# Sum of squares for the FFN norms shared between Pool and DVE, with earlier squares on ACT, and a reordered final down-projection on PE

A Trainium2 kernel in raw Bass, reviewed for correctness before it was run.

## The reference

~~~python
import jax, jax.numpy as jnp
from jax import lax
import numpy as np
D_MODEL = 1024
BATCH = 1
SEQ = 1024
DEPTH = 2
CHUNK = 64
Q_BLOCK = 2 * CHUNK
N_MIXERS = 2
CONV_WIDTH = 3
MIX_WIDTH = D_MODEL
SB_HEADS = 16
SB_HEAD_DIM = MIX_WIDTH // SB_HEADS
N_MEM = 256
MEM_HEADS = 4
MEM_HEAD_DIM = 128
MEM_WIDTH = MEM_HEADS * MEM_HEAD_DIM
IN_WIDTH = 3 * MIX_WIDTH + MEM_WIDTH
OUT_WIDTH = MIX_WIDTH + MEM_WIDTH
D_FF = -(-(8 * D_MODEL) // (3 * 256)) * 256
N_CONV_LAYERS = (DEPTH + N_MIXERS - 1) // N_MIXERS
EPS = 1e-6
kernel_name = "hybrid_shortconv_stickbreaking_memxattn"
def rmsnorm(x, g):
    xf = x.astype(jnp.float32)
    y = xf * lax.rsqrt(jnp.mean(xf * xf, axis=-1, keepdims=True) + EPS)
    return (y * g.astype(jnp.float32)).astype(x.dtype)
def short_conv_mixer(b_gate, c_gate, u, w_conv):
    y = c_gate * u
    y = lax.conv_general_dilated(
        y, w_conv[:, None, :].astype(y.dtype),
        window_strides=(1,),
        padding=[(CONV_WIDTH - 1, 0)],
        dimension_numbers=("NWC", "WIO", "NWC"),
        feature_group_count=y.shape[-1])
    return b_gate * y
def stick_breaking_attention(q, k, v):
    b, h, s, dh = q.shape
    n_blk = s // Q_BLOCK
    scale = dh ** -0.5
    kf = k.astype(jnp.float32)
    vf = v.astype(jnp.float32)
    q_blocks = q.astype(jnp.float32).reshape(b, h, n_blk, Q_BLOCK, dh).transpose(2, 0, 1, 3, 4)
    key_pos = jnp.arange(s)
    def block(args):
        qb, t0 = args
        t = t0 + jnp.arange(Q_BLOCK)
        mask = key_pos[None, :] < t[:, None]
        z = jnp.einsum("bhqd,bhkd->bhqk", qb, kf) * scale
        log_keep = jnp.where(mask, jax.nn.log_sigmoid(-z), 0.0)
        later = lax.cumsum(log_keep, axis=3, reverse=True) - log_keep
        log_a = jax.nn.log_sigmoid(z) + later
        a = jnp.where(mask, jnp.exp(log_a), 0.0)
        return jnp.einsum("bhqk,bhkd->bhqd", a, vf)
    out = lax.map(block, (q_blocks, jnp.arange(n_blk) * Q_BLOCK))
    return out.transpose(1, 2, 0, 3, 4).reshape(b, h, s, dh).astype(q.dtype)
def memory_cross_attention(q, mem_kv, g_q, g_k):
    b, s, _ = q.shape
    m = mem_kv.shape[1]
    k, v = jnp.split(mem_kv, 2, axis=-1)
    qh = rmsnorm(q.reshape(b, s, MEM_HEADS, MEM_HEAD_DIM), g_q)
    kh = rmsnorm(k.reshape(b, m, MEM_HEADS, MEM_HEAD_DIM), g_k)
    vh = v.reshape(b, m, MEM_HEADS, MEM_HEAD_DIM)
    scores = jnp.einsum("bshd,bmhd->bhsm", qh, kh).astype(jnp.float32) * (MEM_HEAD_DIM ** -0.5)
    p = jax.nn.softmax(scores, axis=-1).astype(vh.dtype)
    o = jnp.einsum("bhsm,bmhd->bshd", p, vh)
    return o.reshape(b, s, MEM_WIDTH)
def setup_inputs(seed: int = 0) -> dict:
    key = jax.random.key(seed)
    ks = jax.random.split(key, 13)
    f32 = jnp.float32
    x = jax.random.normal(ks[0], (BATCH, SEQ, D_MODEL), f32)
    mem = jax.random.normal(ks[1], (BATCH, N_MEM, D_MODEL), f32)
    w_in = jax.random.normal(ks[2], (DEPTH, D_MODEL, IN_WIDTH), f32) * D_MODEL ** -0.5
    w_out = jax.random.normal(ks[3], (DEPTH, OUT_WIDTH, D_MODEL), f32) * OUT_WIDTH ** -0.5
    w_mem_kv = jax.random.normal(ks[4], (DEPTH, D_MODEL, 2 * MEM_WIDTH), f32) * D_MODEL ** -0.5
    w_conv = jax.random.normal(ks[5], (N_CONV_LAYERS, CONV_WIDTH, MIX_WIDTH), f32) * CONV_WIDTH ** -0.5
    w_ffn_in = jax.random.normal(ks[6], (DEPTH, D_MODEL, 2 * D_FF), f32) * D_MODEL ** -0.5
    w_ffn_out = jax.random.normal(ks[7], (DEPTH, D_FF, D_MODEL), f32) * D_FF ** -0.5
    g_mix = 1.0 + 0.02 * jax.random.normal(ks[8], (DEPTH, D_MODEL), f32)
    g_mem = 1.0 + 0.02 * jax.random.normal(ks[9], (DEPTH, D_MODEL), f32)
    g_ffn = 1.0 + 0.02 * jax.random.normal(ks[10], (DEPTH, D_MODEL), f32)
    g_q = 1.0 + 0.02 * jax.random.normal(ks[11], (DEPTH, MEM_HEAD_DIM), f32)
    g_k = 1.0 + 0.02 * jax.random.normal(ks[12], (DEPTH, MEM_HEAD_DIM), f32)
    return {"x": x, "mem": mem, "w_in": w_in, "w_out": w_out, "w_mem_kv": w_mem_kv,
            "w_conv": w_conv, "w_ffn_in": w_ffn_in, "w_ffn_out": w_ffn_out,
            "g_mix": g_mix, "g_mem": g_mem, "g_ffn": g_ffn, "g_q": g_q, "g_k": g_k}
def reference(x, mem, w_in, w_out, w_mem_kv, w_conv, w_ffn_in, w_ffn_out,
              g_mix, g_mem, g_ffn, g_q, g_k):
    b, s, _ = x.shape
    for i in range(DEPTH):
        h = rmsnorm(x, g_mix[i])
        proj = h @ w_in[i]
        p0, p1, p2 = jnp.split(proj[..., :3 * MIX_WIDTH], 3, axis=-1)
        q_mem = proj[..., 3 * MIX_WIDTH:]
        if i % N_MIXERS == 0:
            mixed = short_conv_mixer(p0, p1, p2, w_conv[i // N_MIXERS])
        else:
            def heads(t):
                return t.reshape(b, s, SB_HEADS, SB_HEAD_DIM).transpose(0, 2, 1, 3)
            o = stick_breaking_attention(heads(p0), heads(p1), heads(p2))
            mixed = o.transpose(0, 2, 1, 3).reshape(b, s, MIX_WIDTH)
        mem_kv = rmsnorm(mem, g_mem[i]) @ w_mem_kv[i]
        mem_out = memory_cross_attention(q_mem, mem_kv, g_q[i], g_k[i])
        x = x + jnp.concatenate([mixed, mem_out], axis=-1) @ w_out[i]
        h = rmsnorm(x, g_ffn[i])
        gate, up = jnp.split(h @ w_ffn_in[i], 2, axis=-1)
        x = x + (jax.nn.silu(gate) * up) @ w_ffn_out[i]
    return x
_drawn_inputs = setup_inputs
def setup_inputs(seed=0):
    import zlib
    import numpy as np
    out = dict(_drawn_inputs(seed))
    spreads = {}
    factors = {'g_mem': 8.0, 'g_ffn': 3.366, 'g_q': 8.0, 'g_k': 8.0}
    for name, (base, spread) in spreads.items():
        noise = np.random.default_rng([zlib.crc32(name.encode()), seed]).standard_normal(out[name].shape)
        drawn = base * np.exp(spread * noise) if base else spread * noise
        out[name] = __import__('jax').numpy.asarray(drawn.astype(out[name].dtype))
    for name, factor in factors.items():
        out[name] = (out[name] * factor).astype(out[name].dtype)
    return out
~~~

## The kernel before

This version passed the check below.

Parts that the change does not touch are left out, as marked.

~~~python
from contextlib import ExitStack
import numpy as np
import concourse.bass as bass
from concourse import mybir
F32 = mybir.dt.float32
F32R = mybir.dt.float32r
ALU = mybir.AluOpType
ACT = mybir.ActivationFunctionType
AX_X = mybir.AxisListType.X
P = 128
SEQ, DM, LAYERS = 1024, 1024, 2
KB = DM // P
HALF = 512
NMEM, MHEADS = 256, 4
SHEAD = 64
FF = 2816
FBLK = FF // P
FGROUPS = FBLK // 2
EPS = 1e-6
UCOLS = KB * P
WSLOTS = 3
MASKED = -1.0e30
A_UNITS = 2 * MHEADS
B_UNITS = MHEADS
C_UNITS = 3 * KB
E_UNITS = 3 * (KB // 2)
F_UNITS = 6 * FGROUPS
LAYER_UNITS = B_UNITS + C_UNITS + E_UNITS + F_UNITS
UNITS = LAYERS * (A_UNITS + LAYER_UNITS)
# ... lines 30 to 51 left out
def trunk(nc, xT, memT, wpack, vectors, out):
# ... lines 53 to 68 left out
    with ExitStack() as ctx:
        arena_bytes = (nc.sbuf_usable_end - nc.sbuf_base) // 32 * 32 - 32
        arena = ctx.enter_context(nc.sbuf_tensor("arena", [P, arena_bytes // 4], F32))
# ... lines 72 to 80 left out
        def sem(name):
            return ctx.enter_context(nc.semaphore(name))
# ... lines 83 to 88 left out
        R = place("R", [P, SEQ], F32)
# ... lines 90 to 112 left out
        Z = cursor[0]
# ... lines 114 to 139 left out
        ME = Z + 48 * K1 + 32
# ... lines 141 to 167 left out
        ps = ctx.enter_context(nc.psum_tensor("ps", [P, 8, HALF], F32))
        def banks(b, n=2):
            return ps[:, b:b + n, :].rearrange("p a c -> p (a c)")
        d_kv = nc.dram_tensor("d_kv", (LAYERS, 4, P, MHEADS * NMEM), F32R, kind="Internal").ap()
        d_me = nc.dram_tensor("d_me", (P, MHEADS, SEQ), F32, kind="Internal").ap()
        d_mix = nc.dram_tensor("d_mix", (KB - 1, P, SEQ), F32, kind="Internal").ap()
        d_x = nc.dram_tensor("d_x", (P, KB, SEQ), F32, kind="Internal").ap()
# ... lines 175 to 269 left out
        def x_visit(nu, m, h):
            if nu in (1, 3):
                return base["E", nu // 2][2] + 2 * m + h
            return base["end", 0][2] - 2 * KB + 2 * m + h
        def split_order(nu):
            if nu % 2 == 0:
                return [(m, h) for m in range(KB) for h in range(2)]
# ... lines 277 to 280 left out
        def head_place(hh, par):
            rows = slice(0, SHEAD), slice(SHEAD, P)
            return (1 + par if hh else 0), rows[hh], rows[1 - hh]
        CHUNKS_BEFORE = [sum(j % 4 + 1 for j in range(it)) for it in range(9)]
        ITEMS, ROWS, CHUNKS = 8, 16, CHUNKS_BEFORE[8]
        FILL = [(3, 3), (2, 2, 2), (4, 1, 1, 1), (0, 2, 1, 1, 1), (3, 3), (2, 2, 2), (4, 2, 1, 1), (0, 4, 0, 0, 0)]
        assert sum(map(sum, FILL)) == 6 * KB
        ENDS = {}
        steps = 0
        for it, counts in enumerate(FILL):
            for place_, n in enumerate(counts):
                for piece in range(6):
                    if steps < KB * (piece + 1) <= steps + n:
                        ENDS[it, place_] = piece
                steps += n
        assert len(ENDS) == 6
        ln = slice(0, HALF), slice(HALF, SEQ)
        mix_order = [(m, h) for h in range(2) for m in range(KB - 1)] + [(KB - 1, h) for h in range(2)]
        BATCHES = 4 * MHEADS
        @block.sync
        def _(sp):
            for name, src in vectors:
                dst = {"gain": gain, "taps": taps, "g_heads": g_heads}[name]
                sp.dma_start(dst[:], src).then_inc(consts_in, 16)
            for s in range(WSLOTS):
                sp.dma_start(raw[:, s, :], wpack[s]).then_inc(raw_landed[s], 16)
                if s == 0:
                    for h in range(2):
                        sp.dma_start(mem[:, 4 * h:4 * h + 4, :], memT[:, 4 * h:4 * h + 4, :]).then_inc(mem_in[h], 16)
            with sp.Fori(1, UNITS // WSLOTS) as i:
                for s in range(WSLOTS):
                    sp.wait_ge(w_lo_ready, i * WSLOTS + (s + 1 - WSLOTS))
                    sp.dma_start(raw[:, s, :], wpack[bass.ds(i * WSLOTS + s, 1)].rearrange("a p c -> (a p) c")
                                 ).then_inc(raw_landed[s], 16)
            v_end = base["end", LAYERS - 1][2] - 2 * KB
# ... lines 316 to 320 left out
        def _(pool):
# ... lines 322 to 325 left out
            pool.wait_ge(ident_steps, 2)
            pool.affine_select(out=ident[:], in_=ident[:], compare_op=ALU.not_equal, fill=1.0, base=0,
                               pattern=[[-1, P]], channel_multiplier=1).then_inc(ident_steps, 1)
            pool.affine_select(out=mask_f[:], in_=mask_f[:], compare_op=ALU.is_ge,
                               fill=0.0, base=0, pattern=[[1, 2 * P]], channel_multiplier=-1
                               ).then_inc(ident_steps, 1)
            pool.wait_ge(w_hi_ready, 3)
            for h in range(2):
                pool.dma_start(x[:, :, ln[h]], xT[:, :, ln[h]]).then_inc(x_in, 16)
            def add_squares(nu, m):
                for h in range(2):
                    n = 2 * KB * nu + 2 * m + h
                    pool.wait_ge(sq_ready, n + 1)
                    if m > 0:
                        pool.wait_ge(acc_added, n - 1)
                        pool.tensor_tensor(R[:, ln[h]], R[:, ln[h]], squares[min(nu, 1)][:, h, :], ALU.add
                                           ).then_inc(acc_added, 1)
                    else:
                        pool.tensor_copy(R[:, ln[h]], squares[min(nu, 1)][:, h, :]).then_inc(acc_added, 1)
            for i in range(LAYERS):
                for m in range(MHEADS * i, MHEADS * (i + 1)):
                    add_squares(0, m)
                pool.wait_ge(ka_lo_ready, i + 1)
                pool.wait_ge(evacuated, base["A", i][2] + A_UNITS)
                for n, t in enumerate((ka_hi, ka_lo)):
                    pool.dma_start(d_kv[i, n], t[:]).then_inc(kv_stored, 16)
                for n, t in enumerate((va_hi, va_lo)):
                    pool.dma_start(d_kv[i, 2 + n], t[:].rearrange("p a c -> p (a c)")).then_inc(kv_stored, 16)
                pool.wait_ge(kv_stored, 64 * (i + 1))
            for i in range(LAYERS):
                if i > 0:
                    for m in range(KB):
                        add_squares(2 * i, m)
                    pool.wait_ge(evacuated, base["end", i - 1][2])
                for n, t in enumerate((k_hi, k_lo)):
                    pool.dma_start(t[:], d_kv[i, n]).then_inc(kv_loaded, 16)
                for n, t in enumerate((v_hi, v_lo)):
                    pool.dma_start(t[:].rearrange("p a c -> p (a c)"), d_kv[i, 2 + n]).then_inc(kv_loaded, 16)
                if i % 2 == 1:
                    pool.wait_ge(xg_lo_ready, 2 * KB * (2 * i + 1))
                    pool.wait_ge(acc_added, 2 * KB * (2 * i + 1))
                    pool.dma_start(d_x, x[:]).then_inc(x_spilled, 16)
                    for h in range(MHEADS):
# ... lines 369 to 376 left out
                    def pair(hp, last):
                        for it in range(ITEMS):
                            if not (last and it == ITEMS - 1):
                                for r in range(1 if last else 2):
                                    weigh(hp * ROWS + (2 * (it + 1) + r), (it + 1) % 2, r, (it + 1) % 4)
                            if not last:
                                rows = slice(it // 4 * SHEAD, (it // 4 + 1) * SHEAD)
                                toks = slice(it % 4 * 2 * P, (it % 4 + 1) * 2 * P)
                                pool.wait_ge(o_sum_ready, hp * ITEMS + (it + 1))
                                pool.dma_start(d_mix[bass.ds(hp, 1), rows, toks].rearrange("a p c -> (a p) c"),
                                               o_sum[rows, it % 2, :]).then_inc(so_stored[it % 2], 16)
                            elif it == 1:
                                for p in range(2):
                                    pool.wait_ge(so_stored[p], 16 * ITEMS // 2 * (KB - 1))
                                pool.wait_ge(w_used, base["E", i][0])
                                pool.dma_start(mx[:, 0:KB - 1, :], d_mix.rearrange("b p c -> p b c")
                                               ).then_inc(mx_loaded, 16)
                    for r in range(2):
                        weigh(r, 0, r, 0)
                    with pool.Fori(0, KB - 1) as hp:
                        pair(hp, False)
                    pair(KB - 1, True)
        @block.scalar
        def _(act):
            def prep(u, more=0, rounds=0):
                s = u % WSLOTS
                if u >= UNITS:
                    return
                act.wait_ge(raw_landed[s], rounds * 16 + (u // WSLOTS + 1) * 16)
                if u >= WSLOTS:
                    act.wait_ge(w_used, more + (u - WSLOTS + 1))
                act.activation(w_hi[:, s, :], raw[:, s, :], ACT.Copy).then_inc(w_hi_ready, 1)
            def split(nu, m, h):
                i, g = nu // 2, 2 * (nu % 2)
                if nu == 0:
                    act.wait_ge(x_in, 32)
                elif nu == 2:
                    act.wait_ge(evacuated, base["end", 0][2] - 2 * KB + 2 * m + h + 1)
                else:
                    act.wait_ge(w_used, base["F", i][0] - 1)
                    act.wait_ge(evacuated, base["E", i][2] + 2 * m + h + 1)
                act.activation(xg_hi[:, m, ln[h]], x[:, m, ln[h]], ACT.Copy, scale=gain[:, g, i, m:m + 1]
                               ).then_inc(xg_hi_ready, 1)
            def square(nu, m):
                for h in range(2):
                    n = 2 * KB * nu + 2 * m + h
                    if n >= 2:
                        act.wait_ge(acc_added, n - 1)
                    act.activation(squares[min(nu, 1)][:, h, :], x[:, m, ln[h]], ACT.Square).then_inc(sq_ready, 1)
            def norm_root(nu):
                act.wait_ge(stat_full, nu + 1)
# ... lines 428 to 484 left out
            for i in range(LAYERS):
# ... lines 486 to 557 left out
                else:
# ... lines 559 to 586 left out
                    def pair(hp, par, last, first=False):
                        for it in range(ITEMS):
# ... lines 589 to 594 left out
                            if not last and it in (0, 3, 7):
                                prep(u0 + 5 + (it + 1) // 4, hp * 3, hp)
                            if not last and it in (4, 5):
                                project(hp + 1, 1 - par, it - 2)
                            for c in range(2, t + 1):
                                chunk(hp, it, c, first)
                                if it == ITEMS - 1 and not last:
                                    project(hp + 1, 1 - par, 4 + c)
                            rows = slice(hh * SHEAD, (hh + 1) * SHEAD)
                            act.wait_ge(pv_done, hp * CHUNKS + CHUNKS_BEFORE[it + 1])
                            if not (first and it == 0):
                                act.wait_ge(o_sum_ready, hp * ITEMS + it)
                            act.activation(o_low[rows, :], ps[SHEAD:P, 6, 0:2 * P], ACT.Copy
                                           ).then_inc(o_low_ready, 1)
                            if not last and it in (1, 2):
                                project(hp + 1, 1 - par, it - 1)
                    for piece in range(4):
# ... lines 612 to 638 left out
                    if m == KB - 1:
                        if i % 2 == 0:
                            act.wait_ge(conv_step, 5 * KB + 1)
                        else:
                            act.wait_ge(o_sum_ready, ITEMS * KB)
                    act.activation(xg_hi[:, m, ln[h]], source[:, m, ln[h]], ACT.Copy).then_inc(mx_hi_ready, 1)
                prep(u0 + 2)
                if i % 2 == 1:
                    act.wait_ge(me_loaded, 16)
                for m in range(MHEADS):
                    act.activation(me_hi[:, m, :], me_f[:, m, :], ACT.Copy).then_inc(me_hi_ready, 1)
                prep(u0 + 3)
                prep(u0 + 4)
                with act.Fori(1, KB // 2) as pm:
                    for j in range(3):
                        prep(u0 + j + 2, pm * 3, pm)
                u0, f0, v0 = base["F", i]
                nu, a0 = 2 * i + 1, FBLK * i
                for m, h in split_order(nu):
                    split(nu, m, h)
                prep(u0 + 2)
                for m in range(KB):
                    square(nu, m)
                    if m == KB // 2:
                        prep(u0 + 3)
                norm_root(nu)
                norm_spread(nu)
                def silu(blk, blocks, visits):
                    act.wait_ge(evacuated, visits)
                    act.activation(gate[:, blk, :], gate[:, blk, :], ACT.Silu).then_inc(silu_done, 1)
                def products(blocks, dst=act_hi):
                    for blk in range(2):
                        act.wait_ge(prod_ready, blocks + (blk + 1))
                        act.activation(dst[:, blk, :], up[:, blk, :], ACT.Copy).then_inc(act_hi_ready, 1)
                silu(0, a0, v0 + 2)
                silu(1, a0, v0 + 4)
                prep(u0 + 4)
                prep(u0 + 5)
                products(a0)
                with act.Fori(0, FGROUPS - 2) as g:
# ... lines 679 to 692 left out
                prep(n + 5)
                products(a0 + FBLK - 2, act_hi2)
                prep(n + 6)
                prep(n + 7)
                prep(base["end", i][0])
                if i + 1 < LAYERS:
                    for m, h in split_order(nu + 1):
                        split(nu + 1, m, h)
                    prep(base["end", i][0] + 1)
        @block.vector
        def _(dve):
            def prep(u, more=0, rounds=0):
                s = u % WSLOTS
                if u >= UNITS:
                    return
                dve.wait_ge(w_hi_ready, more + (u + 1))
                dve.tensor_tensor(w_lo[:, s, :], raw[:, s, :], fp(w_hi[:, s, :]), ALU.subtract
                                  ).then_inc(w_lo_ready, 1)
            def split(nu, m, h):
                i, g = nu // 2, 2 * (nu % 2)
# ... lines 713 to 790 left out
            for i in range(LAYERS):
# ... lines 792 to 801 left out
                def query_root(h):
                    hd = MHEADS * i + h
                    dve.wait_ge(qstat_full, hd + 1)
                    if hd > 0:
                        dve.wait_ge(rq_ready, hd)
                    dve.tensor_tensor(rq_v[:], ps[:, 3, 0:KB], eps_r2[:], ALU.add).then_inc(rqv_ready, 1)
                    dve.wait_ge(rqs_ready, hd + 1)
                    y, s0 = rq[:, h % 2, :], 4 * hd
# ... lines 810 to 814 left out
                    dve.wait_ge(rq_step, s0 + 3)
                    dve.tensor_scalar(rq_t[:], rq_t[:], -0.5, 1.5, ALU.mult, ALU.add).then_inc(rq_step, 1)
                    dve.wait_ge(rq_step, s0 + 4)
                    dve.tensor_tensor(y, y, rq_t[:], ALU.mult).then_inc(rq_ready, 1)
# ... lines 819 to 844 left out
                dve.wait_ge(root_ready, 2 * i + 1)
                dve.tensor_scalar(eps_r2[:], ps[:, 5, 0:KB], EPS, EPS, ALU.add, ALU.mult).then_inc(eps_r2_ready, 1)
                dve.wait_ge(eps_r2_ready, i + 1)
                norm(2 * i)
# ... lines 849 to 872 left out
                if i % 2 == 0:
# ... lines 874 to 884 left out
                    def convolve(b, at):
# ... lines 886 to 890 left out
                        for j in (1, 0):
                            dve.wait_ge(conv_step, b * 5 + (4 - j))
                            dve.scalar_tensor_tensor(mixed, cy[:, j:j + SEQ], taps[:, j, at], mixed,
                                                     ALU.mult, ALU.add).then_inc(conv_step, 1)
                        dve.wait_ge(conv_step, b * 5 + 5)
                        dve.tensor_tensor(mixed, mixed, cb[:], ALU.mult).then_inc(conv_step, 1)
# ... lines 897 to 900 left out
                else:
# ... lines 902 to 921 left out
                    def lo_part(hp, to, piece):
                        part, half = piece // 2, ln[piece % 2]
                        for hh in range(2):
# ... lines 925 to 927 left out
                            dve.wait_ge(sqk_hi_ready, hp * 12 + ((2, 4)[part] * piece - 4 * part + hh + 1))
                            dve.tensor_tensor(lo, tf[rows, half], fp(hi), ALU.subtract).then_inc(sqk_lo_ready, 1)
                    def values(hp, to, n, b=7):
                        blocks = slice(4 * n, 4 * n + 4)
# ... lines 932 to 1000 left out
                source = mix_f if i % 2 == 0 else mx
                for n, (m, h) in enumerate(mix_order):
                    if i % 2 == 0 and n == 2 * (KB - 1):
                        convolve(KB - 1, slice(KB - 1, KB))
                    dve.wait_ge(mx_hi_ready, 2 * KB * i + n + 1)
                    dve.tensor_tensor(xg_lo[:, m, ln[h]], source[:, m, ln[h]], fp(xg_hi[:, m, ln[h]]), ALU.subtract
# ... lines 1007 to 1017 left out
                def add_pair(pm, block):
                    for j in range(4):
# ... lines 1020 to 1023 left out
                        xs = block(j // 2)[:, ln[j % 2]]
                        dve.tensor_tensor(xs, xs, ps[:, j, :], ALU.add).then_inc(evacuated, 1)
                add_pair(0, lambda a: x[:, a, :])
                with dve.Fori(1, KB // 2 - 1) as pm:
                    for j in range(3):
                        prep(u0 + j + 2, pm * 3)
                    add_pair(pm, lambda a: x[:, bass.ds(pm * 2 + a, 1), :].rearrange("p a c -> p (a c)"))
                nu = 2 * i + 1
                for j in range(3):
                    prep(u0 + 3 * (KB // 2 - 1) + j + 2)
                for m, h in split_order(nu):
                    if m < KB - 2:
                        split(nu, m, h)
                add_pair(KB // 2 - 1, lambda a: x[:, KB - 2 + a, :])
                u0, f0, v0 = base["F", i]
                nu, a0 = 2 * i + 1, FBLK * i
                for m, h in split_order(nu):
                    if m >= KB - 2:
                        split(nu, m, h)
                prep(u0 + 2)
                for m in range(KB):
                    if m == KB // 2 + 1:
                        prep(u0 + 3)
                    for h in range(2):
                        n = 2 * KB * nu + 2 * m + h
                        dve.wait_ge(sq_ready, n + 1)
                        if m > 0:
                            dve.wait_ge(acc_added, n - 1)
                            dve.tensor_tensor(R[:, ln[h]], R[:, ln[h]], squares[1][:, h, :], ALU.add
                                              ).then_inc(acc_added, 1)
                        else:
                            dve.wait_ge(evacuated, v0)
                            dve.tensor_copy(R[:, ln[h]], squares[1][:, h, :]).then_inc(acc_added, 1)
                norm(nu)
                dve.wait_ge(r_ready, nu + 1)
                def fill(dst, blk, f, u, b0):
                    for h in range(2):
                        if h == 0:
                            dve.wait_ge(bank_full, f)
                        else:
                            dve.wait_ge(w_used, u)
                        scaled(dst[:, blk, ln[h]], (b0 + h) % 8, h)
                def product(blk, blocks, visits, hi=act_hi, lo=act_lo):
                    dve.wait_ge(evacuated, visits)
                    dve.wait_ge(silu_done, blocks + (blk + 1))
                    dve.tensor_tensor(up[:, blk, :], gate[:, blk, :], up[:, blk, :], ALU.mult
                                      ).then_inc(prod_ready, 1)
                    dve.wait_ge(act_hi_ready, blocks + (blk + 1))
                    dve.tensor_tensor(lo[:, blk, :], up[:, blk, :], fp(hi[:, blk, :]), ALU.subtract
                                      ).then_inc(act_lo_ready, 1)
                def down(f, u, v, j0, after=None):
                    dve.wait_ge(evacuated, v)
                    for n in range(2 * KB):
# ... lines 1077 to 1079 left out
                        else:
                            dve.wait_ge(w_used, u)
                        dve.tensor_tensor(x[:, m, ln[h]], x[:, m, ln[h]], ps[:, (j0 + n) % 8, :], ALU.add
                                          ).then_inc(evacuated, 1)
                        if after and h == 1 and m > 0:
                            after(m - 1)
                    if after:
# ... lines 1087 to 1095 left out
                with dve.Fori(0, FGROUPS - 2) as g:
                    n, f, v, b = u0 + 4, g * 19 + (f0 + 4), g * 24 + (v0 + 8), g * 2 + (a0 + 2)
                    more = g * 6
                    dve.wait_ge(act_lo_ready, b)
                    prep(n + 2, more)
                    fill(gate, 0, f + 1, more + (n + 1), 2)
                    prep(n + 3, more)
                    fill(gate, 1, f + 2, more + (n + 2), 4)
                    prep(n + 4, more)
                    down(f + 2, more + (n + 4), v + 4, 6)
                    prep(n + 5, more)
                    prep(n + 6, more)
                    fill(up, 0, f + 18, more + (n + 5), 22)
                    prep(n + 7, more)
                    fill(up, 1, f + 19, more + (n + 6), 24)
                    product(0, b, v + 22)
                    product(1, b, v + 24)
                n, f, v, b = (u0 + 4 + 6 * (FGROUPS - 2), f0 + 4 + 19 * (FGROUPS - 2), v0 + 8 + 24 * (FGROUPS - 2),
                              a0 + FBLK - 2)
                dve.wait_ge(act_lo_ready, b)
                prep(n + 2)
                fill(gate, 0, f + 1, n + 1, 2)
                prep(n + 3)
                fill(gate, 1, f + 2, n + 2, 4)
                prep(n + 4)
                fill(up, 0, f + 3, n + 3, 6)
                prep(n + 5)
                fill(up, 1, f + 4, n + 4, 8)
                product(0, b, v + 6, act_hi2, act_lo2)
                product(1, b, v + 8, act_hi2, act_lo2)
                down(f + 4, n + 6, v + 8, 2)
                prep(n + 6)
                prep(n + 7)
                ue, fe, ve = base["end", i]
                prep(ue)
                if i + 1 < LAYERS:
                    down(fe - 15, ue, ve - 16, 2, after=lambda m: [split(nu + 1, m, h) for h in range(2)])
                    prep(ue + 1)
                else:
                    down(fe - 15, ue, ve - 16, 2)
        @block.tensor
        def _(pe):
            def three(out, whi, wlo, mhi, mlo, start, stop):
                pe.matmul(out, whi, mhi, start=start, stop=False)
                pe.matmul(out, whi, mlo, start=False, stop=False)
                return pe.matmul(out, wlo, mhi, start=False, stop=stop)
            def unit(u, more, bank_of, waits, first=None, halves=(0, 1)):
                s = u % WSLOTS
                pe.wait_ge(w_lo_ready, more + (u + 1))
                for h in halves:
                    if waits[h] is not None:
                        pe.wait_ge(evacuated, waits[h])
                    for k in range(KB):
                        if first is not None:
                            pe.wait_ge(xg_lo_ready, split_count(first, k, h))
                        c = slice(k * P, (k + 1) * P)
                        last = three(ps[:, bank_of(h), :], w_hi[:, s, c], w_lo[:, s, c],
                                     xg_hi[:, k, ln[h]], xg_lo[:, k, ln[h]], k == 0, k == KB - 1)
                    last.then_inc(bank_full if h == 0 else w_used, 1)
            def norm(nu):
                pe.wait_ge(acc_added, 2 * KB * (nu + 1))
                for b in range(KB):
                    last = pe.matmul(ps[:, 5, b:b + 1], R[:, b * P:(b + 1) * P], mean_all[:, 0:1], start=True, stop=True)
# ... lines 1159 to 1164 left out
            def memory_keys(i, n):
                u = base["A", i][0] + n
                s = u % WSLOTS
                pe.wait_ge(w_lo_ready, u + 1)
                for k in range(KB):
                    if n == 0:
                        pe.wait_ge(mg_lo_ready, KB * i + k + 1)
                    c = slice(k * P, (k + 1) * P)
                    last = three(ps[:, n, 0:NMEM], w_hi[:, s, c], w_lo[:, s, c], mg_hi[i][:, k, :], mg_lo[i][:, k, :],
                                 k == 0, k == KB - 1)
                last.then_inc(w_used, 1)
# ... lines 1176 to 1185 left out
            for i in range(LAYERS):
# ... lines 1187 to 1198 left out
                for g in range(2):
                    for n in range(2):
                        u = u0 + MHEADS + 2 * g + n
                        s = u % WSLOTS
                        pe.wait_ge(w_lo_ready, u + 1)
                        for mb in range(2):
                            tok = slice(mb * P, (mb + 1) * P)
# ... lines 1206 to 1217 left out
            for i in range(LAYERS):
# ... lines 1219 to 1264 left out
                def quarter_unit(h, q):
                    u, half = u0 + h, q // 2
                    s = u % WSLOTS
                    if q == 0:
                        pe.wait_ge(w_lo_ready, u + 1)
                    if q % 2 == 0:
                        pe.wait_ge(evacuated, v0 + (1 if h == 2 else 5) + half)
# ... lines 1272 to 1296 left out
                for n in range(BATCHES):
# ... lines 1298 to 1306 left out
                    elif n < 14:
                        h, q = (n - 6) // 4, (n - 6) % 4
                        if q == 0:
                            pe.wait_ge(w_lo_ready, base["C", i][0] + 1)
                            pe.wait_ge(evacuated, v0 + 7 + h)
                        s = base["C", i][0] % WSLOTS
# ... lines 1313 to 1329 left out
                else:
# ... lines 1331 to 1345 left out
                    def project(hp, piece, ks=range(KB), first=False):
                        part, h = piece // 2, piece % 2
                        s = (u0 + part) % WSLOTS
                        if 0 in ks:
                            if h == 0:
                                pe.wait_ge(w_lo_ready, hp * 3 + (u0 + part + 1))
                            if not first:
                                pe.wait_ge(evacuated, hp * 6 + (v0 + piece))
# ... lines 1354 to 1392 left out
                    def pair(hp, par, last, first=False):
# ... lines 1394 to 1401 left out
                        for it in range(ITEMS):
# ... lines 1403 to 1408 left out
                            for r in range(2):
                                if it < ITEMS - 1:
                                    z(hp * ROWS + (2 * (it + 1) + r), par, (it + 1) // 4, r, (it + 1) % 4,
                                      False)
                                elif not last:
                                    z(hp * ROWS + (ROWS + r), 1 - par, 0, r, 0, False)
                                fill(FILL[it][r])
                            if it == 0:
                                pe.wait_ge(vT_lo_ready, hp * 2 + 2)
                            for c in range(t + 1):
                                if c > 0:
                                    fill(FILL[it][c + 1])
                                    if it == ITEMS - 1 and not last and c % 2 == 1:
                                        turn_values(hp + 1, c // 2)
                                weighted(hp, it, c, par, first)
# ... lines 1424 to 1441 left out
                def out_pair(pm, first):
                    for ks in (range(KB - 1), range(KB - 1, KB)) if first else (range(KB),):
                        for a in range(2):
                            s = (u0 + a) % WSLOTS
                            if 0 in ks:
                                pe.wait_ge(w_lo_ready, pm * 3 + (u0 + a + 1))
                            for h in range(2):
                                if not first:
                                    pe.wait_ge(evacuated, pm * 4 + (v0 + 2 * a + h - 3))
                                for k in ks:
                                    if first and a == 0:
                                        pe.wait_ge(mx_lo_ready, 2 * KB * i + mix_order.index((k, h)) + 1)
                                    c = slice(k * P, (k + 1) * P)
                                    last = three(ps[:, 2 * a + h, :], w_hi[:, s, c], w_lo[:, s, c],
                                                 xg_hi[:, k, ln[h]], xg_lo[:, k, ln[h]], k == 0, False)
                            if KB - 1 in ks:
                                last.then_inc(w_used, 1)
                    s = (u0 + 2) % WSLOTS
                    pe.wait_ge(w_lo_ready, pm * 3 + (u0 + 3))
                    if first:
                        pe.wait_ge(me_lo_ready, MHEADS * (i + 1))
                    for a in range(2):
                        for h in range(2):
                            for k in range(MHEADS):
                                c = slice((2 * k + a) * P, (2 * k + a + 1) * P)
                                last = three(ps[:, 2 * a + h, :], w_hi[:, s, c], w_lo[:, s, c],
                                             me_hi[:, k, ln[h]], me_lo[:, k, ln[h]], False, k == MHEADS - 1)
                            last.then_inc(w_used if a == 1 and h == 1 else bank_full, 1)
                out_pair(0, True)
                with pe.Fori(1, KB // 2) as pm:
                    out_pair(pm, False)
                u0, f0, v0 = base["F", i]
                def down(n, more, blocks, v, j0, hi=act_hi, lo=act_lo):
                    for j in range(2):
                        pe.wait_ge(w_lo_ready, more + (n + j + 1))
                    pe.wait_ge(act_lo_ready, blocks)
                    for q in range(2 * KB):
                        m, h = q // 2, q % 2
                        pe.wait_ge(evacuated, v + (q - 5))
                        for j in range(2):
                            s, c = (n + j) % WSLOTS, slice(m * P, (m + 1) * P)
                            last = three(ps[:, (j0 + q) % 8, :], w_hi[:, s, c], w_lo[:, s, c],
                                         hi[:, j, ln[h]], lo[:, j, ln[h]], j == 0, j == 1)
                        if q < 2 * KB - 1:
                            last.then_inc(bank_full, 1)
                        else:
                            last.then_inc(w_used, 2)
                unit(u0, 0, lambda h: h, (v0 - 3, v0 - 2), first=2 * i + 1)
                unit(u0 + 1, 0, lambda h: 2 + h, (v0 - 1, v0))
                unit(u0 + 2, 0, lambda h: 6 + h, (None, None))
                norm(2 * i + 1)
                pe.wait_ge(diag_ready, 2 * i + 2)
                spread_factors(diag, 4, spread)
                unit(u0 + 3, 0, lambda h: h, (v0 + 1, v0 + 2))
                with pe.Fori(0, FGROUPS - 2) as g:
                    n, more, v = u0 + 4, g * 6, g * 24 + (v0 + 8)
                    unit(n, more, lambda h: 2 + h, (v - 5, v - 4))
                    unit(n + 1, more, lambda h: 4 + h, (v - 3, v - 2))
                    down(n + 2, more, g * 2 + (FBLK * i + 2), v + 4, 6)
                    unit(n + 4, more, lambda h: (22 + h) % 8, (v + 15, v + 16))
                    unit(n + 5, more, lambda h: (24 + h) % 8, (v + 17, v + 18))
                n, v = u0 + 4 + 6 * (FGROUPS - 2), v0 + 8 + 24 * (FGROUPS - 2)
                for j in range(4):
                    unit(n + j, 0, lambda h: (2 + 2 * j + h) % 8, (v + 2 * j - 5, v + 2 * j - 4))
                down(n + 4, 0, FBLK * (i + 1) - 2, v + 8, 2)
                down(n + 6, 0, FBLK * (i + 1), v + 24, 2, act_hi2, act_lo2)
def kernel(x, mem, w_in, w_out, w_mem_kv, w_conv, w_ffn_in, w_ffn_out, g_mix, g_mem, g_ffn, g_q, g_k):
    import concourse.bacc as bacc
    from concourse.bass_utils import run_bass_kernel_spmd
    def blocks(v):
        v = np.asarray(v)
        return np.ascontiguousarray(np.moveaxis(v.reshape(*v.shape[:-1], KB, P), -1, 0))
    weights = [np.asarray(w) for w in (w_in, w_out, w_mem_kv, w_ffn_in, w_ffn_out)]
    arrays = {
        "xT": np.ascontiguousarray(np.asarray(x)[0].reshape(SEQ, KB, P).transpose(2, 1, 0)),
        "memT": np.ascontiguousarray(np.asarray(mem)[0].reshape(NMEM, KB, P).transpose(2, 1, 0)),
        "wpack": pack_weights(*weights),
        "gain": blocks(np.stack([np.asarray(g) for g in (g_mix, g_mem, g_ffn)])),
        "taps": blocks(np.asarray(w_conv)[0]),
        "g_heads": np.ascontiguousarray(np.stack([np.asarray(g_q), np.asarray(g_k)]).transpose(2, 0, 1)),
    }
    nc = bacc.Bacc("TRN2", target_bir_lowering=False, num_devices=1)
    ap = {n: nc.dram_tensor(n, a.shape, F32, kind="ExternalInput").ap() for n, a in arrays.items()}
    out = nc.dram_tensor("out", (P, KB, SEQ), F32, kind="ExternalOutput").ap()
# ... lines 1526 to 1530 left out
~~~

## The change

The change shortens the stretch between the output projection and the FFN of each layer. For the odd norms, Pool now accumulates the squares of the first six channel blocks while DVE finishes the last residual adds and splits. DVE adds only the last two blocks, and ACT starts three squares before the last splits. At the end of the FFN, the last down-projection runs the first weight unit over four banks while the second unit is still being prepared, and DVE prepares the first of those units earlier.

~~~diff
--- before.py
+++ after.py
@@ -340,8 +340,10 @@
                         pool.wait_ge(acc_added, n - 1)
                         pool.tensor_tensor(R[:, ln[h]], R[:, ln[h]], squares[min(nu, 1)][:, h, :], ALU.add
                                            ).then_inc(acc_added, 1)
                     else:
+                        if nu % 2 == 1:
+                            pool.wait_ge(evacuated, base["E", nu // 2][2])
                         pool.tensor_copy(R[:, ln[h]], squares[min(nu, 1)][:, h, :]).then_inc(acc_added, 1)
             for i in range(LAYERS):
                 for m in range(MHEADS * i, MHEADS * (i + 1)):
                     add_squares(0, m)
@@ -395,8 +397,10 @@
                         weigh(r, 0, r, 0)
                     with pool.Fori(0, KB - 1) as hp:
                         pair(hp, False)
                     pair(KB - 1, True)
+                for m in range(KB - 2):
+                    add_squares(2 * i + 1, m)
         @block.scalar
         def _(act):
             def prep(u, more=0, rounds=0):
                 s = u % WSLOTS
@@ -653,12 +657,15 @@
                     for j in range(3):
                         prep(u0 + j + 2, pm * 3, pm)
                 u0, f0, v0 = base["F", i]
                 nu, a0 = 2 * i + 1, FBLK * i
-                for m, h in split_order(nu):
+                for n, (m, h) in enumerate(split_order(nu)):
+                    if n == 2 * (KB - 2):
+                        for b in range(3):
+                            square(nu, b)
                     split(nu, m, h)
                 prep(u0 + 2)
-                for m in range(KB):
+                for m in range(3, KB):
                     square(nu, m)
                     if m == KB // 2:
                         prep(u0 + 3)
                 norm_root(nu)
@@ -1040,21 +1047,15 @@
                 for m, h in split_order(nu):
                     if m >= KB - 2:
                         split(nu, m, h)
                 prep(u0 + 2)
-                for m in range(KB):
-                    if m == KB // 2 + 1:
-                        prep(u0 + 3)
+                prep(u0 + 3)
+                for m in (KB - 2, KB - 1):
                     for h in range(2):
                         n = 2 * KB * nu + 2 * m + h
                         dve.wait_ge(sq_ready, n + 1)
-                        if m > 0:
-                            dve.wait_ge(acc_added, n - 1)
-                            dve.tensor_tensor(R[:, ln[h]], R[:, ln[h]], squares[1][:, h, :], ALU.add
-                                              ).then_inc(acc_added, 1)
-                        else:
-                            dve.wait_ge(evacuated, v0)
-                            dve.tensor_copy(R[:, ln[h]], squares[1][:, h, :]).then_inc(acc_added, 1)
+                        dve.wait_ge(acc_added, n - 1)
+                        dve.tensor_tensor(R[:, ln[h]], R[:, ln[h]], squares[1][:, h, :], ALU.add).then_inc(acc_added, 1)
                 norm(nu)
                 dve.wait_ge(r_ready, nu + 1)
                 def fill(dst, blk, f, u, b0):
                     for h in range(2):
@@ -1122,10 +1123,10 @@
                 prep(n + 5)
                 fill(up, 1, f + 4, n + 4, 8)
                 product(0, b, v + 6, act_hi2, act_lo2)
                 product(1, b, v + 8, act_hi2, act_lo2)
+                prep(n + 6)
                 down(f + 4, n + 6, v + 8, 2)
-                prep(n + 6)
                 prep(n + 7)
                 ue, fe, ve = base["end", i]
                 prep(ue)
                 if i + 1 < LAYERS:
@@ -1470,22 +1471,26 @@
                 out_pair(0, True)
                 with pe.Fori(1, KB // 2) as pm:
                     out_pair(pm, False)
                 u0, f0, v0 = base["F", i]
-                def down(n, more, blocks, v, j0, hi=act_hi, lo=act_lo):
-                    for j in range(2):
+                def down(n, more, blocks, v, j0, hi=act_hi, lo=act_lo, ahead=0):
+                    pe.wait_ge(act_lo_ready, blocks)
+                    for j in range(2 if ahead == 0 else 1):
                         pe.wait_ge(w_lo_ready, more + (n + j + 1))
-                    pe.wait_ge(act_lo_ready, blocks)
-                    for q in range(2 * KB):
+                    order = [(q, 0) for q in range(ahead)] + [(q, 1) for q in range(ahead)] + \
+                            [(q, j) for q in range(ahead, 2 * KB) for j in range(2)]
+                    for q, j in order:
                         m, h = q // 2, q % 2
-                        pe.wait_ge(evacuated, v + (q - 5))
-                        for j in range(2):
-                            s, c = (n + j) % WSLOTS, slice(m * P, (m + 1) * P)
-                            last = three(ps[:, (j0 + q) % 8, :], w_hi[:, s, c], w_lo[:, s, c],
-                                         hi[:, j, ln[h]], lo[:, j, ln[h]], j == 0, j == 1)
-                        if q < 2 * KB - 1:
+                        if j == 0:
+                            pe.wait_ge(evacuated, v + (q - 5))
+                        elif ahead and q == 0:
+                            pe.wait_ge(w_lo_ready, n + 2)
+                        s, c = (n + j) % WSLOTS, slice(m * P, (m + 1) * P)
+                        last = three(ps[:, (j0 + q) % 8, :], w_hi[:, s, c], w_lo[:, s, c],
+                                     hi[:, j, ln[h]], lo[:, j, ln[h]], j == 0, j == 1)
+                        if j == 1 and q < 2 * KB - 1:
                             last.then_inc(bank_full, 1)
-                        else:
+                        elif j == 1:
                             last.then_inc(w_used, 2)
                 unit(u0, 0, lambda h: h, (v0 - 3, v0 - 2), first=2 * i + 1)
                 unit(u0 + 1, 0, lambda h: 2 + h, (v0 - 1, v0))
                 unit(u0 + 2, 0, lambda h: 6 + h, (None, None))
@@ -1503,9 +1508,9 @@
                 n, v = u0 + 4 + 6 * (FGROUPS - 2), v0 + 8 + 24 * (FGROUPS - 2)
                 for j in range(4):
                     unit(n + j, 0, lambda h: (2 + 2 * j + h) % 8, (v + 2 * j - 5, v + 2 * j - 4))
                 down(n + 4, 0, FBLK * (i + 1) - 2, v + 8, 2)
-                down(n + 6, 0, FBLK * (i + 1), v + 24, 2, act_hi2, act_lo2)
+                down(n + 6, 0, FBLK * (i + 1), v + 24, 2, act_hi2, act_lo2, ahead=4)
 def kernel(x, mem, w_in, w_out, w_mem_kv, w_conv, w_ffn_in, w_ffn_out, g_mix, g_mem, g_ffn, g_q, g_k):
     import concourse.bacc as bacc
     from concourse.bass_utils import run_bass_kernel_spmd
     def blocks(v):
~~~

## The check

The check is the build for the chip, then a run in the instruction-level simulator with its race detector on. The run must end, and the outputs must be finite and agree with the reference within bounds. The ways it can end:

A. it passes
B. a data race: two accesses to the same memory (SBUF, PSUM or DRAM) that nothing orders, a PSUM bank conflict among them
C. a semaphore race: a wait that different increments can meet, or an increment or clear that is not ordered with a wait and can change what the wait sees
D. deadlock or hang: instructions wait on each other for ever, whether the build finds the cycle, the simulator stops, or the run times out
E. NaN or inf turns up in an output or on the way
F. wrong values: finite, but they differ from the reference by more than the check allows
G. a read of memory that was never written or still holds another tile's data, or an access out of bounds
H. the build refuses the kernel: no space, an operand or instruction that the hardware rules do not allow, or a check of the builder such as low-precision accumulation
I. the chip stops the program with an error

## The review, before the run

**Accumulating into R (least trusted).** `acc_added` used to have one incrementing engine per norm. For odd `nu` it now has two. Pool does blocks 0 to 5, which is 12 additions, and DVE does blocks 6 and 7, which is 4. Write B = 16·nu.

- DVE's first add is n = B+12, on half 0. It waits `acc_added >= n - 1` = B+11. Only Pool can have incremented so far, so Pool's B+10, the previous add on half 0, is done. This wait is sound. Pool's B+11, on half 1, may still be running.
- The add at B+12 then increments `acc_added` itself. The count can reach B+12 as eleven Pool increments plus one from DVE, without Pool's B+11.
- DVE's n = B+13 reads and writes `R[:, ln[1]]` after waiting for B+12. The wait is meant to cover Pool's B+11 on that half, but DVE's own increment can meet it.
- ACT has the same problem. Its square B+13 overwrites `squares[1][:, 1, :]` after `act.wait_ge(acc_added, n - 1)` = B+12, while Pool's B+11 may still be reading that half.

No other line closes this.
- DVE's `sq_ready >= n + 1` reaches ACT's square B+12, and that square waited only for B+11.
- DVE's `prep(u0 + 3)` depends on ACT's prep after block 4, which says nothing about Pool's B+11.
- Pool's own waits point the other way.

The timing is also close. The Trainium skill's "GPSIMD Engine Reference" gives 4497 ns for a 2048-element two-input add, so about 1.1 µs for 512. After Pool's B+10, an ACT square plus a DVE add takes roughly 1.3 µs. Pool probably finishes first, so the values may come out right, but nothing enforces it. The hazard first appears at nu = 1, in layer 0.

At B+14 and B+15 the counts show DVE's previous add on the same half, though still not Pool's B+11. B+13 completed increments require at least one from DVE, B+14 require two, and PE's `2 * KB * (nu + 1)` needs all sixteen.

**R reused early.** Pool's copy waits `evacuated >= base["E", nu // 2][2]`, so the scaled evacuations that appear to be R's last readers come before it. E adds PSUM into x and does not touch R in the lines shown. Safe as far as visible.

**Earlier squares.** ACT's squares of blocks 0 to 2 follow 12 splits, the last of which waits for 12 residual evacuations in E. Those x blocks are therefore final. DVE performs the `m < KB - 2` splits first, which fits that order. The squares now run before the last memory part of E ends. If `squares[1]` shared bytes with `me_hi` or `me_lo`, that would race. The placement is not shown, so a smaller doubt remains.

**Deadlock.** Pool's additions depend only on `sq_ready`, its own increments and `evacuated`. ACT's squares up to block 4 need only Pool. DVE's `prep(u0 + 3)` therefore gets its `w_hi_ready`, and the last splits come before it. No cycle.

**DVE `prep(n + 6)` moved up.** Unit n+6 uses the slot of n+3. ACT waits `w_used >= n + 4`, which `fill(up, 1, f + 4, n + 4, 8)` has already seen. ACT issues it after `products(..., act_hi2)`, whose `prod_ready` increments precede it on DVE. Safe.

**PE `down(..., ahead=4)`.**
- The first four outputs use banks 2 to 5, each with its own open group. The second pass has `start` false, so no group clears another's bits.
- With v as in the caller, q waits `evacuated >= v + 19 + q`. The bank's previous use, q+8 of the earlier `down`, is evacuated at v+17+q. Safe.
- The second unit is gated by `w_lo_ready >= n + 2`. ACT can prepare it once the earlier `down` adds 2 to `w_used`.
- `bank_full` still rises 15 times in q order and `w_used` by 2. With `ahead=0` the order and waits are equivalent to the old code.

**Shapes, dtypes, numerics.** Operand shapes and the order of additions into R are unchanged. Nothing unwritten is read.

Chances: A 9%, B 20%, C 63%, D 3%, E 1%, F 2%, G 1%, H 1%, I 0%.

Forecast: C

## The result

The version failed with a semaphore race.

~~~text
SemaphoreRace: Activation (I-1135) waits for semaphore $117 acc_added >= 28, which can be met by Pool (I-310) (incremented it to 28) and also by DVE (I-3434) (incremented it to 29): on hardware the wait may pass after either.
~~~

## The repair

A later version passed the same check. Against the failing version:

~~~diff
--- before.py
+++ after.py
@@ -1047,19 +1047,19 @@
                 for m, h in split_order(nu):
                     if m >= KB - 2:
                         split(nu, m, h)
                 prep(u0 + 2)
                 prep(u0 + 3)
                 for m in (KB - 2, KB - 1):
                     for h in range(2):
                         n = 2 * KB * nu + 2 * m + h
                         dve.wait_ge(sq_ready, n + 1)
-                        dve.wait_ge(acc_added, n - 1)
+                        dve.wait_ge(acc_added, max(n - 1, 2 * KB * nu + 2 * (KB - 2)))
                         dve.tensor_tensor(R[:, ln[h]], R[:, ln[h]], squares[1][:, h, :], ALU.add).then_inc(acc_added, 1)
                 norm(nu)
                 dve.wait_ge(r_ready, nu + 1)
                 def fill(dst, blk, f, u, b0):
                     for h in range(2):
                         if h == 0:
                             dve.wait_ge(bank_full, f)
                         else:
                             dve.wait_ge(w_used, u)
~~~

## Why

**The fault.** Before the change, one engine raised `acc_added` in each norm: Pool in the even norms, DVE in the odd ones. The change splits the odd norms. Pool runs `for m in range(KB - 2): add_squares(2 * i + 1, m)`. DVE runs `for m in (KB - 2, KB - 1):` and keeps the wait `dve.wait_ge(acc_added, n - 1)`.

That wait lags one addition behind, because consecutive additions alternate between the two halves of `R`. The lag is harmless while one engine makes all the increments, since the count then names one particular addition. At the hand-over between engines it no longer does.

**The arithmetic for nu = 1 (layer 0).** The additions are numbered n = 16·nu + 2·m + h, and norm 0 leaves the count at 16.
- Pool does n = 16 to 27 and takes the count to 28. Its last, n = 27, is block 5, half 1.
- DVE's first is n = 28, block 6, half 0. It waits for 27, which Pool reaches after n = 26. Nothing makes it wait for Pool's n = 27.
- ACT's square n = 29, block 6, half 1, waits `act.wait_ge(acc_added, n - 1)`, that is 28. It needs Pool's n = 27 to have finished reading `squares[1][:, 1, :]`.

Pool's n = 27 and DVE's n = 28 are therefore unordered. Whichever ends first brings the count from 27 to 28.

This fits the message. Activation waits for 28; Pool incremented it to 28 and DVE to 29 in the order the simulator ran, but the wait may pass after either. DVE's own wait for 28 before n = 29 has the same ambiguity, and there the data at stake is `R[:, ln[1]]`. The printed report names only ACT's wait.

**The repair.** One line changes: `dve.wait_ge(acc_added, max(n - 1, 2 * KB * nu + 2 * (KB - 2)))`. For nu = 1 the floor is 16 + 12 = 28, so the four DVE waits become 28, 28, 29 and 30 instead of 27, 28, 29 and 30. Only the first differs.

DVE now makes no increment until all twelve of Pool's are in. Count 28 can come only from Pool's n = 27, and count 29 only from DVE's n = 28. ACT's wait for 28 then really means that Pool has read the half that the square overwrites. DVE's n = 29 also finds Pool's sum in half 1 of `R`. For nu = 3 the same holds with 60 in place of 28.

This is a cure, not a silencing: it adds the missing order between Pool's last addition and DVE's first. It closes no cycle through the lines shown: what Pool's n = 27 waits for (the squares up to its own, its own earlier additions and, at the first copy, `evacuated`) does not depend on DVE's n = 28.

**What has nothing to do with it.** The repair leaves the rest of the change as it was, and that version passed. This covers the early squares on ACT, Pool's new wait on `evacuated` before its copy, the moved `prep` calls and PE's `ahead=4`.

**Not settled.** The run does not show whether the simulated values were right, or whether other waits would have been reported after this one. Giving Pool and DVE a semaphore each would be another way to separate the counts (not run).

## On a chip

It can do harm on a chip. If DVE's n = 28 ends before Pool's n = 27, ACT may overwrite a square that Pool is still reading, and DVE may update half 1 of `R` before Pool's sum lands, so the norm could be silently wrong. This rests on the code and on the Trainium skill's "Trainium Architecture — The Big Picture", by which engines synchronize only through semaphores; how often the timing would fall that way is not shown.

## The review in hindsight

The review was right in letter and place. The deciding step was to ask which increments make up each count: "The count can reach B+12 as eleven Pool increments plus one from DVE, without Pool's B+11." With B = 16 that is the value 28 in the message. It also named the reported waiter, ACT's square B+13.

Its step in closing the alternatives also holds. It says that `sq_ready >= n + 1` "reaches ACT's square B+12", which concerns DVE's first addition: that square waited only for B+11, so it does not order Pool's B+11 before DVE's B+12. The later addition n = B+13 waits for square B+13, and that square's own wait for B+12 is the ambiguous one.

Its guess that "Pool probably finishes first" agrees with the order in the message, where Pool made the count 28 and DVE 29. Its remaining doubt about `squares[1]` sharing bytes with `me_hi` or `me_lo` raised no report in the repaired version, which kept the early squares and passed.

## What to carry to other kernels

When a run of additions counted by one semaphore is split between two engines, redo every wait near the hand-over by asking which sets of increments can produce that count. A wait of `n - 1` that lags by one for two alternating halves names one particular addition while one engine makes all the increments in order, but at the hand-over the second engine's first increment can stand in for the first engine's last. Make the second engine wait for the first engine's full total before it first increments, and check third engines that wait on the same semaphore.
